# Two-layer transformer trunk with gated FFNs and three-branch token mixing

A Trainium2 kernel in Tile, and a series of changes to it. Each change is traced through the code, then its result is given.

The kernel runs two layers of FFN, mixing and FFN over 256 tokens of width 1024. Weights stream through five `raw` slots, nearly in the order of `plan()`; ScalarE and VectorE split most tiles into a `hi` and a `lo` part, and TensorE adds three matmuls per product of such parts into banks of PSUM, most of them `acc` tiles. Some 512-column blocks of an FFN replace eight quarter products by seven (`Seven`): `sums` and `more` prepare the weight sums, and `run` forms the products. Activations, their transposed splits and some temporaries share the tags `s8` (seven slots) and `y` (three). The four loads of `h` and the calls `u.first(k)` from `k` = 1 on wait in the list `opening`, one entry of which is issued after each 512-column chunk of the first weight tiles; data dependencies and slot releases, tracked in traced order, order the engines.

## The inputs

The reference program's inputs, by name, type and shape:

~~~text
x: float32 [1, 256, 1024]
positions: int32 [1, 256]
ffn1_norm: float32 [2, 1024]
ffn1_w_gate: float32 [2, 1024, 2816]
ffn1_w_up: float32 [2, 1024, 2816]
ffn1_w_down: float32 [2, 2816, 1024]
mix_norm: float32 [2, 1024]
w_in: float32 [2, 1024, 5536]
mla_q_norm: float32 [2, 256]
mla_w_uq: float32 [2, 256, 768]
mla_kv_norm: float32 [2, 128]
mla_w_ukv: float32 [2, 128, 1024]
diff_lambda_q1: float32 [2, 32]
diff_lambda_k1: float32 [2, 32]
diff_lambda_q2: float32 [2, 32]
diff_lambda_k2: float32 [2, 32]
diff_subln: float32 [2, 64]
pool_w: float32 [2, 4, 128, 128]
pool_b: float32 [2, 4, 128]
pool_scale: float32 [2, 512]
w_branch: float32 [2, 3, 512, 1024]
w_out: float32 [2, 1024, 1024]
ffn2_norm: float32 [2, 1024]
ffn2_w_gate: float32 [2, 1024, 2816]
ffn2_w_up: float32 [2, 1024, 2816]
ffn2_w_down: float32 [2, 2816, 1024]
final_norm: float32 [1024]
~~~

## The kernel

This version passes the check below. Parts that the changes do not touch are left out, as marked.

~~~python
import math
from contextlib import ExitStack
import numpy as np
import concourse.bass as bass
import concourse.tile as tile
from concourse import mybir
from concourse.masks import make_identity
from concourse._compat import with_exitstack
F32 = mybir.dt.float32
F32R = mybir.dt.float32r
I32 = mybir.dt.int32
BF16 = mybir.dt.bfloat16
AF = mybir.ActivationFunctionType
ALU = mybir.AluOpType
AX = mybir.AxisListType
P = 128
D = 1024
S = 256
DEPTH = 2
DFF = 2816
EPS = 1e-6
KD = D // P
KF = DFF // P
NH = 8
ROPE_HALF = 16
MLA_SCALE = 96.0 ** -0.5
DIFF_SCALE = 32.0 ** -0.5
NEG = -1e30
def sevens(layer, pre):
    return (2048,) if (layer, pre) == (0, "ffn1") else (1024, 2048)
C_CQ, C_DQ, C_DK, C_DV, C_P, C_G = 0, 416, 928, 1440, 1952, 2464
SM_F1, SM_MX, SM_F2, SM_QN, SM_KVN, SM_SUB, SM_PB, SM_PS, SM_N = 0, 8, 16, 24, 26, 27, 28, 32, 36
SM_INV = SM_N * DEPTH
SM_RC = SM_INV + ROPE_HALF
SM_DS = SM_RC + 64
SM_SL = SM_DS + 4
SM_W = SM_SL + NH
def plan():
    tiles = []
    def add(name, layer, k, nk, c, nc_):
        tiles.append((name, layer, k, nk, c, nc_))
    def ffn(layer, pre):
        for c in range(0, 2 * DFF, 1024):
            blocks = range(c, min(c + 1024, 2 * DFF), 512)
            order = [(b, k) for k in (0, 4) for b in blocks] if c == 0 else [(b, k) for b in blocks for k in (0, 4)]
            if c // 2 in sevens(layer, pre):
                order = [(c, 0), (c + 512, 0), (c + 512, 4), (c, 4)]
            for b, k in order:
                add(f"{pre}_gu", layer, k, 4, b, 512)
        for half in range(2):
            for k in range(0, KF, 4):
                add(f"{pre}_w_down", layer, k, min(4, KF - k), half * 512, 512)
    for l in range(DEPTH):
        ffn(l, "ffn1")
        for c, n in ((C_CQ, 416), (C_P, 512), (C_DQ, 512)):
            for k in (0, 4):
# ... lines 57 to 73 left out
        ffn(l, "ffn2")
    return tiles
@with_exitstack
def trunk(ctx, tc, x, xt, positions, wall, small, lamrow, fnorm, out):
# ... lines 78 to 82 left out
    const = ctx.enter_context(tc.tile_pool(name="const", bufs=1))
    wp = ctx.enter_context(tc.tile_pool(name="wp", bufs=3))
    s8 = ctx.enter_context(tc.tile_pool(name="s8", bufs=1))
    tp = ctx.enter_context(tc.tile_pool(name="tp", bufs=2))
    sp = ctx.enter_context(tc.tile_pool(name="sp", bufs=4))
    pa = ctx.enter_context(tc.tile_pool(name="pa", bufs=4, space=bass.MemoryType.PSUM))
    pt = ctx.enter_context(tc.tile_pool(name="pt", bufs=3, space=bass.MemoryType.PSUM))
    po = ctx.enter_context(tc.tile_pool(name="po", bufs=1, space=bass.MemoryType.PSUM))
    def acc():
        return pa.tile([P, 512], F32, tag="acc", name="acc")
    def trp():
        return pt.tile([P, 512], F32, tag="tr", name="tr")
    def big(shape, dt, name):
        return s8.tile(shape, dt, tag="s8", name=name, bufs=7)
    def big2(shape, dt, name):
        return s8.tile(shape, dt, tag="y", name=name, bufs=3)
    h = const.tile([P, 2, D], F32, name="h")
    ident = const.tile([P, P], F32, name="ident")
    sm = const.tile([P, SM_W], F32, name="sm")
    mhalf = const.tile([P, 16], F32, name="mhalf")
    nc.scalar.dma_start(out=sm, in_=small)
    xT = s8.tile([P, KD, S], F32, tag="s8", name="xT", bufs=7)
    idle = const.tile([P, 256], BF16, name="idle")
    nc.vector.memset(idle, 0.0)
    ps_idle = trp()
    def idling(n):
        for i in range(n):
            nc.tensor.matmul(ps_idle[:, :256], lhsT=idle[:, :P], rhs=idle, start=True, stop=True)
    idling(24)
    make_identity(nc, ident)
    nc.vector.memset(mhalf, -0.5)
    def col(l, at, n=1):
        return sm[:, l * SM_N + at:l * SM_N + at + n]
    def wsrc(spec):
        _, _, _, nk, _, n = spec
        return wall[offs[spec]:offs[spec] + P * nk * n].rearrange("(p k n) -> p k n", p=P, k=nk)
    RAWS = 5
    latest = [None]
    def wraw(spec):
        latest[0] = spec
        raw = wp.tile([P, spec[3], spec[5]], F32, tag="raw", name="raw", bufs=RAWS)
        nc.sync.dma_start(out=raw, in_=wsrc(spec))
        return raw
    opening = []
    order_of = {t: i for i, t in enumerate(plan())}
    pending_splits = {}
    def wsplit(spec):
        if spec not in pending_splits:
            pending_splits[spec] = wsplit_now(spec)
        return pending_splits.pop(spec)
    def ahead():
        i = order_of[latest[0]] + 1
        if i < len(order_of):
            spec = plan()[i]
            pending_splits[spec] = wsplit_now(spec)
    def wsplit_now(spec):
        latest[0] = spec
        _, _, _, nk, _, n = spec
        raw = wp.tile([P, nk, n], F32, tag="raw", name="raw", bufs=RAWS)
        hi = wp.tile([P, nk, n], F32R, tag="hi", name="hi")
        lo = wp.tile([P, nk, n], F32R, tag="lo", name="lo")
        first = offs[spec] < 6 * P * 2048
        fl = lambda a: a.rearrange("p k n -> p (k n)")
        rawf, hif, lof = fl(raw), fl(hi), fl(lo)
        def split(ks):
            nc.scalar.copy(out=hif[:, ks], in_=rawf[:, ks])
            nc.vector.tensor_tensor(out=lof[:, ks], in0=rawf[:, ks], in1=hif[:, ks].bitcast(F32), op=ALU.subtract)
        if first:
            for k in range(nk):
                nc.sync.dma_start(out=raw[:, k], in_=wsrc(spec)[:, k])
                split(slice(k * n, (k + 1) * n))
                if opening:
                    opening.pop(0)()
            return hi, lo
        nc.sync.dma_start(out=raw, in_=wsrc(spec))
        step = nk * n // (1 if spec[0].startswith("ffn") else 2)
        for k in range(0, nk * n, step):
            split(slice(k, k + step))
        return hi, lo
    def mm3(ps, lh, ll, rh, rl, start, stop):
        nc.tensor.matmul(ps, lhsT=lh, rhs=rh, start=start, stop=False)
        nc.tensor.matmul(ps, lhsT=lh, rhs=rl, start=False, stop=False)
        nc.tensor.matmul(ps, lhsT=ll, rhs=rh, start=False, stop=stop)
    flat = lambda a: a.rearrange("p k n -> p (k n)")
    def parts(x):
        hi = wp.tile([P, 4, 512], F32R, tag="hi", name="hi")
        lo = wp.tile([P, 4, 512], F32R, tag="lo", name="lo")
        nc.scalar.copy(out=flat(hi), in_=flat(x))
        nc.vector.tensor_tensor(out=flat(lo), in0=flat(x), in1=flat(hi).bitcast(F32), op=ALU.subtract)
        return hi, lo
    class Seven:
        def __init__(self, xh, xl):
            self.xh, self.xl = xh, xl
            self.sh = None
        def stream(self, uh, ul):
            uf = big2([P, KD, S], F32, "uf")
            f = lambda a: a.rearrange("p k s -> p (k s)")
            nc.vector.tensor_tensor(out=f(uf), in0=f(uh).bitcast(F32), in1=f(ul).bitcast(F32), op=ALU.add)
            sf = big2([P, 4, 4, P], F32, "sf")
            a = lambda i, j: uf[:, 4 * j:4 * j + 4, i * P:(i + 1) * P]
            for dst, x, y, op in ((0, a(1, 0), a(1, 1), ALU.add), (1, sf[:, 0], a(0, 0), ALU.subtract),
                                  (2, a(0, 0), a(1, 0), ALU.subtract), (3, a(0, 1), sf[:, 1], ALU.subtract)):
                nc.vector.tensor_tensor(out=sf[:, dst], in0=x, in1=y, op=op)
            self.sh = big([P, 4, 4, P], F32R, "sh")
            self.sl = big([P, 4, 4, P], F32R, "sl")
            g = lambda x: x.rearrange("p s k q -> p (s k q)")
            nc.scalar.copy(out=g(self.sh), in_=g(sf))
            nc.vector.tensor_tensor(out=g(self.sl), in0=g(sf), in1=g(self.sh).bitcast(F32), op=ALU.subtract)
        def sums(self, specs):
            s11, s12, s22, self.s21 = specs
            self.b12, self.b11, self.b22 = wraw(s12), wraw(s11), wraw(s22)
            self.t1 = big2([P, 4, 512], F32, "t1")
            self.t2 = big([P, 4, 512], F32, "t2")
            sub = lambda o, x, y: nc.vector.tensor_tensor(out=flat(o), in0=flat(x), in1=flat(y), op=ALU.subtract)
            sub(self.t1, self.b12, self.b11)
            sub(self.t2, self.b22, self.t1)
            sub(self.b12, self.b22, self.b12)
            self.p1 = parts(self.b11)
        def more(self):
            self.b21 = wraw(self.s21)
            self.p5 = parts(self.t1)
        def product(self, ps, s, w, onto=False):
            for k in range(4):
                if isinstance(s, tuple):
                    tk = slice(s[0] * P, (s[0] + 1) * P)
                    xh, xl = self.xh(4 * s[1] + k)[:, tk], self.xl(4 * s[1] + k)[:, tk]
                else:
                    xh, xl = self.sh[:, s, k], self.sl[:, s, k]
                wh, wl = w[0][:, k, :], w[1][:, k, :]
                for n, (x, y) in enumerate(((xh, wh), (xh, wl), (xl, wh))):
                    nc.tensor.matmul(ps, lhsT=x, rhs=y, start=not onto and k == 0 and n == 0, stop=k == 3 and n == 2,
                                     skip_group_check=onto)
        def run(self, between):
            add = lambda o, x, y: nc.vector.tensor_tensor(out=o, in0=x, in1=y, op=ALU.add)
            tile_ = lambda name: tp.tile([P, 512], F32, tag="U", name=name, bufs=4)
            a = acc()
            self.product(a, (0, 0), self.p1)
            m1 = tile_("m1")
            nc.scalar.copy(out=m1, in_=a)
            p6 = parts(self.t2)
            d = acc()
            self.product(d, 0, self.p5)
            m5 = tile_("m5")
            nc.scalar.copy(out=m5, in_=d)
            nc.vector.tensor_tensor(out=flat(self.t1), in0=flat(self.b21), in1=flat(self.t2), op=ALU.subtract)
            between()
            p7 = parts(self.b12)
            b = acc()
            self.product(b, 1, p6)
            p2 = parts(self.b21)
            add(m1, b, m1)
            c = acc()
            self.product(c, 2, p7)
            p3 = parts(self.b22)
            u3 = tile_("u3")
            add(u3, c, m1)
            self.product(a, (0, 1), p2, True)
            p4 = parts(self.t1)
            add(m5, u3, m5)
            self.product(d, 3, p3, True)
            self.product(c, (1, 1), p4, True)
            ahead()
            c12 = tile_("c12")
            add(c12, d, m1)
            add(m1, c, m1)
            return (a, c12), (m1, m5)
    def gemm_tokens(specs, xh, xl, n, before=None, tail=1, early=None):
        ps = [acc(), acc()]
        last = specs[-1][2] + specs[-1][3] - 1
        parts = [[s] for s in specs[:-tail]] + [specs[-tail:]]
        for part in parts:
            w = [(s[2] + j, hi[:, j, :], lo[:, j, :]) for s in part for hi, lo in (wsplit(s),) for j in range(s[3])]
            if before and part is parts[-1]:
                before()
            if early and part is parts[0]:
                early()
            order = [(k, wh, wl, t) for k, wh, wl in w for t in range(2)]
            if part is parts[-1]:
                order.sort(key=lambda o: o[3])
            for k, wh, wl, t in order:
                tk = slice(t * P, (t + 1) * P)
                mm3(ps[t][:, :n], xh(k)[:, tk], xl(k)[:, tk], wh, wl, k == 0, k == last)
        return ps
    def rsqrt_mean(dst, src, n):
        nc.vector.tensor_scalar(out=dst, in0=src, scalar1=1.0 / n, scalar2=EPS, op0=ALU.mult, op1=ALU.add)
        nc.gpsimd.tensor_tensor(out=dst, in0=dst, in1=mhalf[:, :dst.shape[1]], op=ALU.pow)
    class Norm:
        def __init__(self, l, at):
            self.l, self.at = l, at
            self.hi = big([P, KD, S], F32R, "uhi")
            self.lo = big([P, KD, S], F32R, "ulo")
            self.ss = sp.tile([P, 2, 2], F32, tag="ss", name="ss", bufs=2)
        def half(self, n):
            for j in range(2):
# ... lines 277 to 283 left out
                for i in range(2):
                    k = n * 4 + j * 2 + i
                    g = col(self.l, self.at + k)
                    src = ps[:, i * S:(i + 1) * S]
                    nc.scalar.activation(out=self.hi[:, k, :], in_=src, func=AF.Identity, scale=g)
# ... lines 289 to 291 left out
            self.squares(n)
        def first(self, k):
            g = col(self.l, self.at + k)
            nc.sync.dma_start(out=xT[:, k, :], in_=xt[k * P:(k + 1) * P])
            nc.vector.tensor_scalar(out=self.hi[:, k, :], in0=xT[:, k, :], scalar1=g, scalar2=None, op0=ALU.mult)
            nc.vector.scalar_tensor_tensor(out=self.lo[:, k, :], in0=xT[:, k, :], scalar=g,
                                           in1=self.hi[:, k, :].bitcast(F32), op0=ALU.mult, op1=ALU.subtract)
        def squares(self, n):
            for t in range(2):
                sq = tp.tile([P, 512], F32, tag="C", name="sq")
                nc.scalar.activation(out=sq, in_=h[:, t, n * 512:(n + 1) * 512], func=AF.Square,
                                     accum_out=self.ss[:, n, t:t + 1])
        def factor(self):
            self.r = sp.tile([P, 2], F32, tag="r", name="r", bufs=2)
            nc.vector.tensor_tensor(out=self.r, in0=self.ss[:, 0, :], in1=self.ss[:, 1, :], op=ALU.add)
            rsqrt_mean(self.r, self.r, D)
        def row(self):
            dg = tp.tile([P, 2, P], F32, tag="C", name="dg")
            for t in range(2):
                nc.vector.tensor_scalar(out=dg[:, t, :], in0=ident, scalar1=self.r[:, t:t + 1], scalar2=None, op0=ALU.mult)
            prb = trp()
            nc.tensor.matmul(prb[:, :S], lhsT=ones, rhs=dg.rearrange("p t q -> p (t q)"), start=True, stop=True)
            rb = tp.tile([P, S], F32, tag="rb", name="rb", bufs=1)
            nc.vector.tensor_copy(out=rb, in_=prb[:, :S])
            return rb
        def xh(self, k):
            return self.hi[:, k, :]
        def xl(self, k):
            return self.lo[:, k, :]
    def split_evac(hi, lo, src, scale=None):
        if scale is None:
            nc.scalar.copy(out=hi, in_=src)
            nc.vector.tensor_tensor(out=lo, in0=src, in1=hi.bitcast(F32), op=ALU.subtract)
        else:
            nc.scalar.activation(out=hi, in_=src, func=AF.Identity, scale=scale)
            nc.vector.scalar_tensor_tensor(out=lo, in0=src, scalar=scale, in1=hi.bitcast(F32),
                                           op0=ALU.mult, op1=ALU.subtract)
    def ffn(l, pre, u, following, midway=None):
        ghi, glo = [], []
        opened = bool(opening)
        def turned(c, g):
            for j in range(0, g[0].shape[1] // P, 2):
                ptr = trp()
                for i in range(2):
                    for t in range(2):
                        nc.tensor.transpose(out=ptr[:, (i * 2 + t) * P:(i * 2 + t + 1) * P],
                                            in_=g[t][:, (j + i) * P:(j + i + 1) * P], identity=ident)
                k = c // P + j
                if k % 8 == 0:
                    ghi.append(big([P, 8, S], F32R, "ghi"))
                    glo.append(big2([P, 8, S], F32R, "glo"))
                split_evac(ghi[k // 8][:, k % 8:k % 8 + 2, :].rearrange("p k s -> p (k s)"),
                           glo[k // 8][:, k % 8:k % 8 + 2, :].rearrange("p k s -> p (k s)"), ptr)
        pending = None
        for c in range(0, DFF, 512):
            n = min(512, DFF - c)
            if c == 1024 and midway:
                midway(g[0][:, :2])
            spec = lambda b, k: (f"{pre}_gu", l, k, 4, b, 512)
            if c == 0:
                ps = [[b() for _ in range(2)] for b in (acc, trp)]
                for k0 in (0, 4):
                    for m in range(2):
                        wh, wl = wsplit(spec(m * 512, k0))
                        for k in range(4):
                            for t in range(2):
                                tk = slice(t * P, (t + 1) * P)
                                mm3(ps[m][t], u.xh(k0 + k)[:, tk], u.xl(k0 + k)[:, tk], wh[:, k, :], wl[:, k, :],
                                    k0 + k == 0, k0 + k == KD - 1)
                if opened:
                    u.squares(0)
                    u.squares(1)
                u.factor()
                seven = Seven(u.xh, u.xl)
                if sevens(l, pre)[0] == 1024:
                    seven.stream(u.hi, u.lo)
            elif c in sevens(l, pre):
                rows = seven.run(lambda: turned(*pending))
                ps = [[rows[t][m] for t in range(2)] for m in range(2)]
            elif n == 512:
                ps = []
                for m in range(2):
                    ps.append(gemm_tokens([spec(2 * c + m * 512, k) for k in (0, 4)], u.xh, u.xl, 512))
                    if m == 0:
                        turned(*pending)
                        if c == 512 and not seven.sh:
                            seven.stream(u.hi, u.lo)
                    elif c + 512 in sevens(l, pre):
                        at = 2 * c + 1024
                        seven.sums([spec(at, 0), spec(at + 512, 0), spec(at + 512, 4), spec(at, 4)])
            else:
                both = gemm_tokens([spec(2 * c, k) for k in (0, 4)], u.xh, u.xl, 512, lambda: turned(*pending))
                ps = [[b[:, m * n:(m + 1) * n] for b in both] for m in range(2)]
            if c + 512 in sevens(l, pre):
                seven.more()
            elif c not in sevens(l, pre):
                ahead()
            g = []
            for t in range(2):
                r = u.r[:, t:t + 1]
                sg = tp.tile([P, n], F32, tag="B", name="sg")
                nc.scalar.activation(out=sg, in_=ps[0][t], func=AF.Silu, scale=r)
                gt = tp.tile([P, n], F32, tag="A", name="g", bufs=4)
                nc.vector.scalar_tensor_tensor(out=gt, in0=ps[1][t], scalar=r, in1=sg, op0=ALU.mult, op1=ALU.mult)
                g.append(gt)
            pending = c, g
        nxt = following() if following else None
        for half in range(2):
            pd = gemm_tokens([(f"{pre}_w_down", l, k, min(4, KF - k), half * 512, 512) for k in range(0, KF, 4)],
                             lambda k: ghi[k // 8][:, k % 8, :], lambda k: glo[k // 8][:, k % 8, :], 512,
                             tail=1 if nxt else 2, early=(lambda: turned(*pending)) if half == 0 else None)
            for t in range(2):
                hs = h[:, t, half * 512:(half + 1) * 512]
                nc.vector.scalar_tensor_tensor(out=hs, in0=pd[t], scalar=0.5, in1=hs, op0=ALU.mult, op1=ALU.add)
            if nxt:
                nxt.half(half)
            elif l == DEPTH - 1 and pre == "ffn2":
                last_half(half)
        return nxt
    cosk = const.tile([P, 2, ROPE_HALF], F32, name="cosk")
    sink = const.tile([P, 2, ROPE_HALF], F32, name="sink")
    cosq = const.tile([P, 2, ROPE_HALF], F32, name="cosq")
    sinq = const.tile([P, 2, ROPE_HALF], F32, name="sinq")
    mask = const.tile([P, S], F32, name="mask")
    ndist = const.tile([P, 2, S], F32, name="ndist")
    neglam = const.tile([P, DEPTH], F32, name="neglam")
    subc = const.tile([P, DEPTH], F32, name="subc")
    groups = [(0, range(p, NH, 2), P) for p in range(2)]
    groups += [(1, range(p + 4 * j, p + 4 * j + 4, 2), S) for j in range(2) for p in range(2)]
    def tables(after):
        pi = sp.tile([P, 2], I32, tag="pi", name="pi", bufs=1)
        pr = tp.tile([P, S], I32, tag="C", name="pr")
# ... lines 424 to 428 left out
        ci = sp.tile([P, 2, 2], I32, tag="ci", name="ci", bufs=1)
        cf = sp.tile([P, 2, 2], F32, tag="cf", name="cf", bufs=1)
        ri = tp.tile([P, 2, S], I32, tag="C", name="ri")
        rf = tp.tile([P, 2, S], F32, tag="B", name="rf")
# ... lines 433 to 449 left out
        pf = sp.tile([P, 2], F32, tag="pf", name="pf", bufs=1)
        nc.vector.tensor_copy(out=pf, in_=pi)
        ang = sp.tile([P, 2, ROPE_HALF], F32, tag="ang", name="ang", bufs=1)
        kk = sp.tile([P, 2, ROPE_HALF], F32, tag="kk", name="kk", bufs=1)
# ... lines 454 to 460 left out
        for bits in (5, 13, 21, 40):
            c = math.floor(rest * 2.0 ** bits) / 2.0 ** bits if bits < 40 else rest
            rest -= c
            nc.vector.scalar_tensor_tensor(out=ang, in0=kk, scalar=-c, in1=ang, op0=ALU.mult, op1=ALU.add)
# ... lines 465 to 472 left out
        lr = tp.tile([P, DEPTH, 4, 32], F32, tag="C", name="lr")
        nc.scalar.dma_start(out=lr.rearrange("p l f d -> p (l f d)"), in_=lamrow.broadcast_to([P, DEPTH * P]))
        lpr = tp.tile([P, DEPTH, 2, 32], F32, tag="C", name="lpr")
        nc.vector.tensor_tensor(out=lpr, in0=lr[:, :, 0::2, :], in1=lr[:, :, 1::2, :], op=ALU.mult)
        le = sp.tile([P, DEPTH, 2], F32, tag="le", name="le", bufs=1)
# ... lines 478 to 484 left out
    def rope(eng, dst1, dst2, x1, x2, cos, sin, shape, out_shape=None):
        tmp = [sp.tile(shape, F32, tag="rt", name="rt", bufs=4) for _ in range(4)]
        eng.tensor_tensor(out=tmp[0], in0=x1, in1=cos, op=ALU.mult)
        eng.tensor_tensor(out=tmp[1], in0=x2, in1=sin, op=ALU.mult)
        eng.tensor_tensor(out=tmp[2], in0=x2, in1=cos, op=ALU.mult)
        eng.tensor_tensor(out=tmp[3], in0=x1, in1=sin, op=ALU.mult)
        b = [t.broadcast_to(out_shape) if out_shape else t for t in tmp]
        eng.tensor_tensor(out=dst1, in0=b[0], in1=b[1], op=ALU.subtract)
        eng.tensor_tensor(out=dst2, in0=b[2], in1=b[3], op=ALU.add)
    def mixing(l, u, following):
        wi = lambda c, n: [("w_in", l, k, 4, c, n) for k in (0, 4)]
        ps = gemm_tokens(wi(C_CQ, 416), u.xh, u.xl, 416)
        u.factor()
        rb = u.row()
        sq2 = sp.tile([P, 2, 2], F32, tag="sq2", name="sq2", bufs=2)
        r2 = sp.tile([P, 2], F32, tag="r2", name="r2", bufs=2)
        nc.vector.tensor_tensor(out=r2, in0=u.r, in1=u.r, op=ALU.mult)
        for t in range(2):
            for i, (a, b) in enumerate(((0, 256), (256, 384))):
                sq = tp.tile([P, 512], F32, tag="C", name="sq")
# ... lines 505 to 512 left out
        for t in range(2):
            nc.vector.tensor_scalar(out=sq2[:, t, :], in0=sq2[:, t, :], scalar1=u.r[:, t:t + 1], scalar2=None, op0=ALU.mult)
            c = tp.tile([P, 512], F32, tag="B", name="c")
            nc.vector.tensor_scalar(out=c[:, :256], in0=ps[t][:, :256], scalar1=sq2[:, t, 0:1], scalar2=None, op0=ALU.mult)
            nc.vector.tensor_scalar(out=c[:, 256:384], in0=ps[t][:, 256:384], scalar1=sq2[:, t, 1:2], scalar2=None, op0=ALU.mult)
            kr = sp.tile([P, 32], F32, tag="kr", name="kr", bufs=2)
# ... lines 519 to 522 left out
        cTh = tp.tile([P, 3, S], F32R, tag="cTh", name="cTh", bufs=1)
        cTl = tp.tile([P, 3, S], F32R, tag="cTl", name="cTl", bufs=1)
# ... lines 525 to 532 left out
        def gemm_dims(c, evac):
            w = [wsplit(spec) for spec in wi(c, 512)]
            for j in range(2):
                ps = acc()
                for i in range(2):
                    m = j * 2 + i
                    for k in range(KD):
                        wh, wl = w[k // 4]
                        mm3(ps[:, i * S:(i + 1) * S], wh[:, k % 4, m * P:(m + 1) * P], wl[:, k % 4, m * P:(m + 1) * P],
                            u.xh(k), u.xl(k), k == 0, k == KD - 1)
                evac(j, ps.rearrange("p (i s) -> p i s", i=2))
        def scaled(dst, const_):
            def evac(j, ps):
                for i in range(2):
                    nc.vector.scalar_tensor_tensor(out=dst[:, j * 2 + i, :], in0=ps[:, i, :], scalar=const_(j * 2 + i), in1=rb,
                                                   op0=ALU.mult, op1=ALU.mult)
            return evac
        yT = {}
        gemm_dims(C_P, scaled(pT, lambda j: 1.0))
# ... lines 552 to 568 left out
        for t in range(2):
            cb = cosq[:, t:t + 1, :].broadcast_to([P, 4, 16])
            sb = sinq[:, t:t + 1, :].broadcast_to([P, 4, 16])
            for j in range(2):
# ... lines 573 to 577 left out
                qn = tp.tile([P, 4, 96], F32, tag="qn", name="qn", bufs=4)
                qns.append((t, j, qn))
                qr = sp.tile([P, 4, 32], F32, tag="qr", name="qr", bufs=2)
# ... lines 581 to 602 left out
        def scores_mla(g):
            qt, hds, nk = groups[g]
            ps = trp()
            for i, hd in enumerate(hds):
                nc.tensor.matmul(ps[:, i * nk:(i + 1) * nk], lhsT=qT[:, hd, qt * P:(qt + 1) * P], rhs=kT[:, hd, :nk],
                                 start=True, stop=True)
            return ps
        def scores_diff(g):
            qt, hds, nk = groups[g]
            ps = [trp(), trp()]
            for i, hd in enumerate(hds):
                for m in range(2):
                    a = ((hd % 2) * 2 + m) * 32
                    nc.tensor.matmul(ps[m][:, i * nk:(i + 1) * nk], lhsT=dqT[a:a + 32, hd // 2, qt * P:(qt + 1) * P],
                                     rhs=dkT[a:a + 32, hd // 2, :nk], start=True, stop=True)
            return ps
        def softmax(g, ps, bias, sums, slope):
            qt, hds, nk = groups[g]
            nh = len(hds)
            e = tp.tile([P, 512], F32, tag="A", name="e", bufs=4)
            mx = sp.tile([P, 4], F32, tag="mx", name="mx")
# ... lines 624 to 635 left out
        def attend(g, e, v, o):
# ... lines 637 to 640 left out
            eT = tp.tile([P, 512], F32, tag="C", name="eT")
# ... lines 642 to 648 left out
        def heads(ap):
            return ap.rearrange("p (h d) -> p h d", h=NH)
        def over64(ap):
            return ap.rearrange("p (h o) -> p h o", o=1).broadcast_to([P, NH, 64])
        def finish(branch, qt, o1, scale):
            y = yT[branch]
            ptr = trp()
            for j in range(4):
                nc.tensor.transpose(out=ptr[:, j * P:(j + 1) * P], in_=o1[:, j * P:(j + 1) * P], identity=ident)
            split_evac(y[:, 0, :, qt * P:(qt + 1) * P], y[:, 1, :, qt * P:(qt + 1) * P],
                       ptr.rearrange("p (j q) -> p j q", j=4), scale)
        def normalised(o, sums):
            rs = sp.tile([P, NH], F32, tag="rs", name="rs")
            nc.vector.reciprocal(out=rs, in_=sums)
            o1 = tp.tile([P, 512], F32, tag="B", name="o1")
            nc.vector.tensor_tensor(out=heads(o1), in0=heads(o), in1=over64(rs), op=ALU.mult)
            return o1
        yT[0] = big2([P, 2, 4, S], F32R, "y0")
        late = []
        for qt in range(2):
            o = po.tile([P, 512], F32, tag="o", name="o")
            sums = sp.tile([P, NH], F32, tag="sum", name="sums")
            for g in range(6):
# ... lines 672 to 674 left out
                hs = slice(hds[0], hds[-1] + 1, 2)
                e = softmax(g, scores_mla(g), mask[:, S - nk:], sums[:, hs], False)
                attend(g, e, v8[:, 0], o)
            late.append((0, qt, normalised(o, sums), None))
            if qt == 1:
                finish(*late.pop(0))
        gemm_dims(C_DK, scaled(dkT, lambda j: 1.0))
        ps = gemm_tokens(wi(C_DV, 512), u.xh, u.xl, 512)
        for t in range(2):
# ... lines 684 to 702 left out
        for j in range(2):
            ps = acc()
            for i in range(2):
                g = 2 * j + i
                nc.tensor.matmul(ps[:, i * S:(i + 1) * S], lhsT=pw[:, g, :], rhs=pT[:, g, :], start=True, stop=True)
            y = tp.tile([P, 2, S], F32, tag="C", name="yp")
            for i in range(2):
# ... lines 710 to 714 left out
        for qt in range(2):
            o = po.tile([P, 512], F32, tag="o", name="o")
            s0 = sp.tile([P, NH], F32, tag="sum", name="s0")
            s1 = sp.tile([P, NH], F32, tag="sum1", name="s1", bufs=2)
            for g in range(6):
# ... lines 720 to 724 left out
                sc = scores_diff(g)
                e0 = softmax(g, sc[0], bs, s0[:, sl2], True)
                e1 = softmax(g, sc[1], bs, s1[:, sl2], True)
                cf = sp.tile([P, 4], F32, tag="cfd", name="cfd")
                nc.vector.reciprocal(out=cf[:, :nh], in_=s1[:, sl2])
# ... lines 730 to 737 left out
            sq = tp.tile([P, 512], F32, tag="C", name="sq")
            nc.vector.tensor_tensor(out=sq, in0=o1, in1=o1, op=ALU.mult)
            hs = sp.tile([P, NH], F32, tag="hs", name="hs")
# ... lines 741 to 746 left out
        rh = sp.tile([P, 2], F32, tag="rh", name="rh", bufs=2)
# ... lines 748 to 755 left out
        def merged(half):
            for j in range(2):
                ptr = trp()
                for i in range(2):
                    for t in range(2):
                        nc.tensor.transpose(out=ptr[:, (i * 2 + t) * P:(i * 2 + t + 1) * P],
                                            in_=m[:, half, t, (2 * j + i) * P:(2 * j + i + 1) * P], identity=ident)
                split_evac(mT[half][:, 0, 2 * j:2 * j + 2, :].rearrange("p k s -> p (k s)"),
                           mT[half][:, 1, 2 * j:2 * j + 2, :].rearrange("p k s -> p (k s)"), ptr, 0.5)
        m = big([P, 2, 2, 512], F32, "m")
        mT = big([P, 2, 4, S], F32R, "mT0"), big([P, 2, 4, S], F32R, "mT1")
        for half in range(2):
            for n, i in enumerate((2, 0, 1)):
                while n == 2 and late:
                    finish(*late.pop(0))
                ps = gemm_tokens([(f"w_branch{i}", l, 0, 4, half * 512, 512)],
                                 lambda k: yT[i][:, 0, k, :], lambda k: yT[i][:, 1, k, :], 512)
                if half and n == 0:
                    merged(0)
                for t in range(2):
# ... lines 776 to 779 left out
                    else:
                        tmp = tp.tile([P, 512], F32, tag="C", name="tmp")
# ... lines 782 to 784 left out
        for half in range(2):
            ps = gemm_tokens([("w_out", l, k, 4, half * 512, 512) for k in (0, 4)],
                             lambda k: mT[k // 4][:, 0, k % 4, :], lambda k: mT[k // 4][:, 1, k % 4, :], 512,
                             (lambda: merged(1)) if half == 0 else None)
            for t in range(2):
                hs = h[:, t, half * 512:(half + 1) * 512]
                nc.vector.tensor_tensor(out=hs, in0=ps[t], in1=hs, op=ALU.add)
            nxt.half(half)
        return nxt
    ones = const.tile([P, P], F32, name="ones")
    nc.vector.memset(ones, 1.0)
    hf = {}
    def last_half(n):
        if n == 0:
            hf["fn"] = big([P, D], F32, "fn")
            nc.scalar.dma_start(out=hf["fn"], in_=fnorm.broadcast_to([P, D]))
            hf["ss"] = sp.tile([P, 2, 2], F32, tag="ss", name="ss", bufs=2)
            hf["o"] = big([P, 2, D], F32, "of")
            hf["r"] = sp.tile([P, 2], F32, tag="r", name="r", bufs=2)
        ss, o, r = hf["ss"], hf["o"], hf["r"]
        ns = slice(n * 512, (n + 1) * 512)
        for t in range(2):
            sq = tp.tile([P, 512], F32, tag="C", name="sq")
            nc.scalar.activation(out=sq, in_=h[:, t, ns], func=AF.Square, accum_out=ss[:, n, t:t + 1])
            rt, s_ = r[:, t:t + 1], ss[:, n, t:t + 1]
            nc.vector.tensor_tensor(out=o[:, t, ns], in0=h[:, t, ns], in1=hf["fn"][:, ns], op=ALU.mult)
            if n == 0:
                nc.vector.tensor_scalar(out=rt, in0=s_, scalar1=1.0 / D, scalar2=EPS, op0=ALU.mult, op1=ALU.add)
                continue
            nc.vector.scalar_tensor_tensor(out=rt, in0=s_, scalar=1.0 / D, in1=rt, op0=ALU.mult, op1=ALU.add)
            nc.gpsimd.tensor_tensor(out=rt, in0=rt, in1=mhalf[:, :1], op=ALU.pow)
            nc.vector.tensor_scalar(out=o[:, t, :512], in0=o[:, t, :512], scalar1=rt, scalar2=None, op0=ALU.mult)
            nc.sync.dma_start(out=out[t * P:(t + 1) * P, :512], in_=o[:, t, :512])
            nc.scalar.activation(out=o[:, t, 512:], in_=o[:, t, 512:], func=AF.Identity, scale=rt)
            nc.scalar.dma_start(out=out[t * P:(t + 1) * P, 512:], in_=o[:, t, 512:])
    u = Norm(0, SM_F1)
    u.first(0)
    opening += [lambda k=k: u.first(k) for k in range(1, KD)] + [lambda: None] * 5
    opening += [lambda t=t, n=n: nc.sync.dma_start(out=h[:, t, n * 512:(n + 1) * 512],
                                                   in_=x[t * P:(t + 1) * P, n * 512:(n + 1) * 512])
                for n in range(2) for t in range(2)]
    for l in range(DEPTH):
        u = ffn(l, "ffn1", u, lambda: Norm(l, SM_MX), tables if l == 0 else None)
        u = mixing(l, u, lambda: Norm(l, SM_F2))
        u = ffn(l, "ffn2", u, (lambda: Norm(l + 1, SM_F1)) if l + 1 < DEPTH else None)
def packed_weights(inputs):
    arrays = {k: inputs[k] for k in ("ffn1_w_down", "w_in", "mla_w_uq", "w_out", "ffn2_w_down")}
    for pre in ("ffn1", "ffn2"):
        w = [inputs[f"{pre}_w_{n}"] for n in ("gate", "up")]
        arrays[f"{pre}_gu"] = np.concatenate([m[:, :, c:c + 512] for c in range(0, DFF, 512) for m in w], axis=2)
    ukv = inputs["mla_w_ukv"].reshape(DEPTH, P, NH, 2, 64)
    arrays["ukv"] = ukv.transpose(0, 1, 3, 2, 4).reshape(DEPTH, P, 1024)
    arrays["pool"] = inputs["pool_w"].reshape(DEPTH, 4 * P, P)
    for i in range(3):
        arrays[f"w_branch{i}"] = inputs["w_branch"][:, i]
    parts = []
    for name, l, k, nk, c, n in plan():
        block = arrays[name][l, k * P:(k + nk) * P, c:c + n]
        parts.append(block.reshape(nk, P, n).transpose(1, 0, 2).reshape(-1))
    return np.concatenate(parts)
def packed_small(inputs):
    small = np.zeros((P, SM_W), np.float32)
    for l in range(DEPTH):
        b = l * SM_N
        for at, name in ((SM_F1, "ffn1_norm"), (SM_MX, "mix_norm"), (SM_F2, "ffn2_norm"), (SM_QN, "mla_q_norm"),
                         (SM_KVN, "mla_kv_norm"), (SM_PB, "pool_b"), (SM_PS, "pool_scale")):
            v = inputs[name][l].reshape(-1, P)
            small[:, b + at:b + at + v.shape[0]] = v.T
        small[:64, b + SM_SUB] = inputs["diff_subln"][l]
        small[64:, b + SM_SUB] = inputs["diff_subln"][l]
# ... lines 855 to 859 left out
    for g in range(4):
        small[:, SM_RC + g * 16:SM_RC + (g + 1) * 16] = np.float32(1) / np.minimum(np.arange(16) + 1, 2 << g).astype(np.float32)
    return small
def kernel(**inputs):
    import concourse.bacc as bacc
# ... lines 865 to 876 left out
    aps = [nc.dram_tensor(k, a.shape, mybir.dt.from_np(a.dtype), kind="ExternalInput").ap() for k, a in arrays.items()]
    out = nc.dram_tensor("out", (S, D), F32, kind="ExternalOutput").ap()
    with tile.TileContext(nc) as tc:
        trunk(tc, *aps, out)
    r = run_bass_kernel_spmd(nc, [arrays], core_ids=[0])
    return r.results[0]["out"].reshape(1, S, D)
~~~

## The check

Each version is built for the chip and then run in the instruction-level simulator with its race detector on. The run must end, and the outputs must be finite and agree with the reference within bounds. A version can fail by a data race (a PSUM bank conflict among them), a semaphore race, a deadlock, NaN or inf, wrong values, a read of memory that it has not written, or a refusal by the build. The simulator fills memory that was never written with NaN and refuses most reads of bytes that still belong to an earlier tile. Tile gives a tile its slot at its first write; tiles of one tag take their slots in the order in which the code first writes them, while other ready work may be reordered; a deadlock over slots is found when the kernel is built.

## Change 1, to the kernel above

~~~diff
--- before.py
+++ after.py
@@ -197,8 +197,8 @@
             sub(self.t1, self.b12, self.b11)
             sub(self.t2, self.b22, self.t1)
             sub(self.b12, self.b22, self.b12)
+        def more(self):
             self.p1 = parts(self.b11)
-        def more(self):
             self.b21 = wraw(self.s21)
             self.p5 = parts(self.t1)
         def product(self, ps, s, w, onto=False):
@@ -219,33 +219,33 @@
             self.product(a, (0, 0), self.p1)
             m1 = tile_("m1")
             nc.scalar.copy(out=m1, in_=a)
-            p6 = parts(self.t2)
+            p2 = parts(self.b21)
             d = acc()
             self.product(d, 0, self.p5)
             m5 = tile_("m5")
             nc.scalar.copy(out=m5, in_=d)
+            between()
+            p6 = parts(self.t2)
+            self.product(a, (0, 1), p2, True)
             nc.vector.tensor_tensor(out=flat(self.t1), in0=flat(self.b21), in1=flat(self.t2), op=ALU.subtract)
-            between()
-            p7 = parts(self.b12)
+            p3 = parts(self.b22)
             b = acc()
             self.product(b, 1, p6)
-            p2 = parts(self.b21)
+            u2 = tile_("u2")
+            add(u2, b, m1)
+            p4 = parts(self.t1)
+            self.product(d, 3, p3, True)
+            p7 = parts(self.b12)
+            c = acc()
+            self.product(c, (1, 1), p4)
+            add(u2, d, u2)
+            self.product(b, 2, p7, True)
+            ahead()
+            c21 = tile_("c21")
             add(m1, b, m1)
-            c = acc()
-            self.product(c, 2, p7)
-            p3 = parts(self.b22)
-            u3 = tile_("u3")
-            add(u3, c, m1)
-            self.product(a, (0, 1), p2, True)
-            p4 = parts(self.t1)
-            add(m5, u3, m5)
-            self.product(d, 3, p3, True)
-            self.product(c, (1, 1), p4, True)
-            ahead()
-            c12 = tile_("c12")
-            add(c12, d, m1)
-            add(m1, c, m1)
-            return (a, c12), (m1, m5)
+            add(m5, m1, m5)
+            add(c21, c, m1)
+            return (a, u2), (c21, m5)
     def gemm_tokens(specs, xh, xl, n, before=None, tail=1, early=None):
         ps = [acc(), acc()]
         last = specs[-1][2] + specs[-1][3] - 1
@@ -370,6 +370,11 @@
                 ps = [[rows[t][m] for t in range(2)] for m in range(2)]
             elif n == 512:
                 ps = []
+                if c + 512 in sevens(l, pre):
+                    at = 2 * c + 1024
+                    last = latest[0]
+                    seven.sums([spec(at, 0), spec(at + 512, 0), spec(at + 512, 4), spec(at, 4)])
+                    latest[0] = last
                 for m in range(2):
                     ps.append(gemm_tokens([spec(2 * c + m * 512, k) for k in (0, 4)], u.xh, u.xl, 512))
                     if m == 0:
~~~

The change reorders the products and sums in `run`, moves `parts(self.b11)` from `sums` to `more`, and adds a `seven.sums` call before the `m` loop while the later one stays. Two things are to be checked: whether `a`, `b`, `c` and `d` hold the intended partial sums at every read, and whether both `seven.sums` calls find `raw`, `y` and `s8` slots that come free.

`nc.scalar.copy(out=m1, in_=a)` reads P1 from `a` before `self.product(a, (0, 1), p2, True)` adds P2. `d` holds P5 when `m5` copies it and P5+P3 at `add(u2, d, u2)`. `b` holds P6 at `add(u2, b, m1)` and P6+P7 at `add(m1, b, m1)`; `c` holds P4 alone. The four `acc` tiles are four 2 KiB banks, and the Trainium skill, "PSUM — Partial Sum Buffer", says written bits stay set until a starting matmul covers that bank, so `onto` adds. The return is P1+P2, P1+P6+P5+P3, then U3+P4 and U3+P5 with U3 = P1+P6+P7: the four blocks.

With `p1` made in `more`, the first `seven.sums` leaves nothing to read later; its `raw`, `t1` and `t2` tiles end with its three `sub` calls. The second call's three `raw` tiles plus `b21` make four of five. At `c` = 1536 `y` holds two `glo` and `t1`, three of three; `s8` holds `hi`, `lo`, `sh`, `sl`, two `ghi` and `t2`, seven of seven. `run` ends `t1` and `t2` before `c` = 2560 opens the third `glo` and `ghi`. Of the three `hi`/`lo` pairs, `p6`, `p3`, `p4`, `p7` and the tile of `ahead()` take those of `p1`, `p5`, `p2`, `p6` and `p3` in turn, whose products are printed earlier.

Verdict: it passes the check.

Result: the version passed the check.

## Change 2, on top of change 1

~~~diff
--- before.py
+++ after.py
@@ -381,9 +381,6 @@
                         turned(*pending)
                         if c == 512 and not seven.sh:
                             seven.stream(u.hi, u.lo)
-                    elif c + 512 in sevens(l, pre):
-                        at = 2 * c + 1024
-                        seven.sums([spec(at, 0), spec(at + 512, 0), spec(at + 512, 4), spec(at, 4)])
             else:
                 both = gemm_tokens([spec(2 * c, k) for k in (0, 4)], u.xh, u.xl, 512, lambda: turned(*pending))
                 ps = [[b[:, m * n:(m + 1) * n] for b in both] for m in range(2)]
@@ -824,7 +821,7 @@
             nc.scalar.dma_start(out=out[t * P:(t + 1) * P, 512:], in_=o[:, t, 512:])
     u = Norm(0, SM_F1)
     u.first(0)
-    opening += [lambda k=k: u.first(k) for k in range(1, KD)] + [lambda: None] * 5
+    opening += [lambda: None] + [lambda k=k: u.first(k) for k in range(1, KD)] + [lambda: None] * 7
     opening += [lambda t=t, n=n: nc.sync.dma_start(out=h[:, t, n * 512:(n + 1) * 512],
                                                    in_=x[t * P:(t + 1) * P, n * 512:(n + 1) * 512])
                 for n in range(2) for t in range(2)]
~~~

The change removes the `seven.sums` call inside the `m` loop, leaving the one before it, and lengthens `opening` with one empty entry in front and seven in place of five in the middle. Two things are to be checked: whether every load of `h` is popped from `opening` before `u.squares` reads `h`, and whether `latest` names the right tile when `ahead` runs after the single `seven.sums`.

In the first FFN the pass `c == 0` calls `wh, wl = wsplit(spec(m * 512, k0))` four times. Those are the first four tiles, below `6 * P * 2048`, with `nk` = 4, so `opening.pop(0)()` runs 16 times before `u.squares(0)`. The list now holds 1 + 7 + 7 + 4 = 19 entries. The first 15 are empty entries and `u.first(k)` calls; the 16th loads `h[:, 0, 0:512]`. The other three loads stay in the list until `ahead()` splits the fifth tile, printed after the squares.

`squares(0)` reads `h[:, t, n * 512:(n + 1) * 512]` for both `t`. At `t` = 0 the load stands in front of it. At `t` = 1 it reads `h[:, 1, 0:512]`, which no traced instruction has written; a load traced later cannot order an earlier read.

`latest` is restored after `seven.sums`, moves on with each `wsplit_now` in `gemm_tokens`, and is set to `self.s21` by `more`. That is the last tile of the block in `plan()`, so `ahead` names the right one. The fault is the read of `h`.

Verdict: it reads memory that it has not written, or goes out of bounds.

Result: the version read memory that it had not written, or went out of bounds.

~~~text
RuntimeError: Attempt to read data for sbuf tensor h_79 (id: 6) accessed memory that's uninitialized
~~~

## Change 3, on top of change 1

~~~diff
--- before.py
+++ after.py
@@ -27,7 +27,7 @@
 DIFF_SCALE = 32.0 ** -0.5
 NEG = -1e30
 def sevens(layer, pre):
-    return (2048,) if (layer, pre) == (0, "ffn1") else (1024, 2048)
+    return (2048,) if (layer, pre) == (0, "ffn1") else (1536,)
 C_CQ, C_DQ, C_DK, C_DV, C_P, C_G = 0, 416, 928, 1440, 1952, 2464
 SM_F1, SM_MX, SM_F2, SM_QN, SM_KVN, SM_SUB, SM_PB, SM_PS, SM_N = 0, 8, 16, 24, 26, 27, 28, 32, 36
 SM_INV = SM_N * DEPTH
@@ -197,8 +197,8 @@
             sub(self.t1, self.b12, self.b11)
             sub(self.t2, self.b22, self.t1)
             sub(self.b12, self.b22, self.b12)
+            self.p1 = parts(self.b11)
         def more(self):
-            self.p1 = parts(self.b11)
             self.b21 = wraw(self.s21)
             self.p5 = parts(self.t1)
         def product(self, ps, s, w, onto=False):
@@ -381,9 +381,6 @@
                         turned(*pending)
                         if c == 512 and not seven.sh:
                             seven.stream(u.hi, u.lo)
-                    elif c + 512 in sevens(l, pre):
-                        at = 2 * c + 1024
-                        seven.sums([spec(at, 0), spec(at + 512, 0), spec(at + 512, 4), spec(at, 4)])
             else:
                 both = gemm_tokens([spec(2 * c, k) for k in (0, 4)], u.xh, u.xl, 512, lambda: turned(*pending))
                 ps = [[b[:, m * n:(m + 1) * n] for b in both] for m in range(2)]
@@ -824,7 +821,7 @@
             nc.scalar.dma_start(out=out[t * P:(t + 1) * P, 512:], in_=o[:, t, 512:])
     u = Norm(0, SM_F1)
     u.first(0)
-    opening += [lambda k=k: u.first(k) for k in range(1, KD)] + [lambda: None] * 5
+    opening += [lambda: None] + [lambda k=k: u.first(k) for k in range(1, KD)] + [lambda: None] * 4
     opening += [lambda t=t, n=n: nc.sync.dma_start(out=h[:, t, n * 512:(n + 1) * 512],
                                                    in_=x[t * P:(t + 1) * P, n * 512:(n + 1) * 512])
                 for n in range(2) for t in range(2)]
~~~

The change uses one seven-product block at 1536 outside the first FFN, moves `parts(self.b11)` back into `sums`, drops the later `seven.sums` call and shifts `opening` by one entry. Two things are to be checked: whether the `hi` and `lo` slots suffice while `p1` lives across the `gemm_tokens` calls, and whether `opening` is emptied before `u.squares` reads `h`.

`self.p1 = parts(self.b11)` in `sums` writes one `hi`/`lo` pair, which `self.product(a, (0, 0), self.p1)` in `run` reads last. When it is written, `ahead()` of the preceding pass has left one pair pending: two of three slots. `gemm_tokens` with `tail=1` issues the matmuls of one tile before it calls `wsplit` for the next, so the three further splits and then `p5` take turns on the two slots that `p1` does not hold, each freed by matmuls printed earlier. None of those matmuls waits for `p1`.

For a block at 1536, `between()` turns the columns of `c` = 1024 and opens a second `glo` and `ghi` while `t1` and `t2` live. `y` then holds two `glo` and `t1`, three of three; `s8` holds `hi`, `lo`, `sh`, `sl`, two `ghi` and `t2`, seven of seven.

`opening` has 1 + 7 + 4 + 4 = 16 entries. The four tiles of `c == 0` pop 4 × 4 = 16 before `u.squares(0)`, so the last four pops issue all four loads of `h` in front of their reader.

Verdict: it passes the check.

Result: the version passed the check.

## Change 4, to the kernel above

~~~diff
--- before.py
+++ after.py
@@ -197,8 +197,8 @@
             sub(self.t1, self.b12, self.b11)
             sub(self.t2, self.b22, self.t1)
             sub(self.b12, self.b22, self.b12)
+        def more(self):
             self.p1 = parts(self.b11)
-        def more(self):
             self.b21 = wraw(self.s21)
             self.p5 = parts(self.t1)
         def product(self, ps, s, w, onto=False):
@@ -370,15 +370,17 @@
                 ps = [[rows[t][m] for t in range(2)] for m in range(2)]
             elif n == 512:
                 ps = []
+                if c + 512 in sevens(l, pre):
+                    at = 2 * c + 1024
+                    last = latest[0]
+                    seven.sums([spec(at, 0), spec(at + 512, 0), spec(at + 512, 4), spec(at, 4)])
+                    latest[0] = last
                 for m in range(2):
                     ps.append(gemm_tokens([spec(2 * c + m * 512, k) for k in (0, 4)], u.xh, u.xl, 512))
                     if m == 0:
                         turned(*pending)
                         if c == 512 and not seven.sh:
                             seven.stream(u.hi, u.lo)
-                    elif c + 512 in sevens(l, pre):
-                        at = 2 * c + 1024
-                        seven.sums([spec(at, 0), spec(at + 512, 0), spec(at + 512, 4), spec(at, 4)])
             else:
                 both = gemm_tokens([spec(2 * c, k) for k in (0, 4)], u.xh, u.xl, 512, lambda: turned(*pending))
                 ps = [[b[:, m * n:(m + 1) * n] for b in both] for m in range(2)]
@@ -819,7 +821,7 @@
             nc.scalar.dma_start(out=out[t * P:(t + 1) * P, 512:], in_=o[:, t, 512:])
     u = Norm(0, SM_F1)
     u.first(0)
-    opening += [lambda k=k: u.first(k) for k in range(1, KD)] + [lambda: None] * 5
+    opening += [lambda: None] + [lambda k=k: u.first(k) for k in range(1, KD)] + [lambda: None] * 4
     opening += [lambda t=t, n=n: nc.sync.dma_start(out=h[:, t, n * 512:(n + 1) * 512],
                                                    in_=x[t * P:(t + 1) * P, n * 512:(n + 1) * 512])
                 for n in range(2) for t in range(2)]
~~~

The change moves the `seven.sums` call ahead of the `m` loop with `latest` restored, moves `parts(self.b11)` into `more`, and shifts `opening` by one empty entry. Two things are to be checked: whether every `u.first(k)` and load of `h` in `opening` precedes its readers, and whether five `raw` slots suffice while `b12`, `b11` and `b22` stay live across the `gemm_tokens` calls.

`opening` now lists one empty entry, `u.first(1)` to `u.first(7)`, four empty entries and four loads: 16. Tile one pops the empty entry and `u.first(1)` to `u.first(3)`; with the direct `u.first(0)`, `u.xh(0)` to `u.xh(3)` are written before the matmuls of `k0` = 0. Tile two pops `u.first(4)` to `u.first(7)`, ahead of the matmuls of `k0` = 4. Tile three pops the four empty entries and tile four the four loads, and `u.squares(0)` is printed after all four tiles. Every reader has its writer in front of it.

`seven.sums` takes three `raw` slots for `b12`, `b11` and `b22`, and two remain. The tile that `ahead()` split earlier has already been read out of its `raw` slot. The two `gemm_tokens` calls need three more `raw` tiles, each free once the `nc.scalar.copy` and subtraction of its own split have read it, and neither reads a tile of `sums`. `more` adds `b21`, the fourth. In `run`, `p7`, `p2` and `p3` read out `b12`, `b21` and `b22` before `ahead()` asks for its slot. Five suffice. `t1` and `t2`, now written before `turned` opens the second `glo` and `ghi` at `c` = 1536, fill `y` and `s8` with the same three and seven tiles as before.

Verdict: it passes the check.

Result: the version passed the check.

## Change 5, on top of change 3

~~~diff
--- before.py
+++ after.py
@@ -27,7 +27,7 @@
 DIFF_SCALE = 32.0 ** -0.5
 NEG = -1e30
 def sevens(layer, pre):
-    return (2048,) if (layer, pre) == (0, "ffn1") else (1536,)
+    return (2048,) if (layer, pre) == (0, "ffn1") else (1024, 2048)
 C_CQ, C_DQ, C_DK, C_DV, C_P, C_G = 0, 416, 928, 1440, 1952, 2464
 SM_F1, SM_MX, SM_F2, SM_QN, SM_KVN, SM_SUB, SM_PB, SM_PS, SM_N = 0, 8, 16, 24, 26, 27, 28, 32, 36
 SM_INV = SM_N * DEPTH
@@ -197,8 +197,8 @@
             sub(self.t1, self.b12, self.b11)
             sub(self.t2, self.b22, self.t1)
             sub(self.b12, self.b22, self.b12)
+        def more(self):
             self.p1 = parts(self.b11)
-        def more(self):
             self.b21 = wraw(self.s21)
             self.p5 = parts(self.t1)
         def product(self, ps, s, w, onto=False):
~~~

The change returns the later FFNs to seven-product blocks at 1024 and 2048 and moves `parts(self.b11)` from `sums` to `more`. Two things are to be checked: whether `t1` and `t2`, written before `turned` opens new `glo` and `ghi` tiles, leave enough `y` and `s8` slots, and whether the `raw` slots suffice with `b11` live until `more`.

In the later FFNs `seven.stream` runs at `c == 0`, and its `uf` and `sf` are read out there, so `y` is empty when `sums` writes `t1` at `c` = 512. `turned` then opens the first `glo`: two of three. `s8` holds `hi`, `lo`, `sh`, `sl`, `t2` and the first `ghi`: six of seven. `run` reads `t2` last in the subtraction into `t1`, and `t1` last in `p4 = parts(self.t1)`. At `c` = 1536 new `t1` and `t2` precede the second `glo` and `ghi`, giving three of three and seven of seven. `between()` at 2048 turns `k` = 12 and 14, which opens no new `glo` or `ghi`, and the third pair opens at `c` = 2560, after `run` has ended `t1`, `t2`, `sh` and `sl`. Layer 0's first FFN has the same counts from 1536 on.

`b12`, `b11` and `b22` hold three `raw` slots across both `gemm_tokens` calls. Three further weight tiles pass through the other two, each freed by its own split. `more` reads `b11` into `p1` and then loads `b21`: four tiles, five slots.

Verdict: it passes the check.

Result: the version passed the check.

## Change 6, on top of change 3

~~~diff
--- before.py
+++ after.py
@@ -197,8 +197,8 @@
             sub(self.t1, self.b12, self.b11)
             sub(self.t2, self.b22, self.t1)
             sub(self.b12, self.b22, self.b12)
+        def more(self):
             self.p1 = parts(self.b11)
-        def more(self):
             self.b21 = wraw(self.s21)
             self.p5 = parts(self.t1)
         def product(self, ps, s, w, onto=False):
@@ -821,7 +821,7 @@
             nc.scalar.dma_start(out=out[t * P:(t + 1) * P, 512:], in_=o[:, t, 512:])
     u = Norm(0, SM_F1)
     u.first(0)
-    opening += [lambda: None] + [lambda k=k: u.first(k) for k in range(1, KD)] + [lambda: None] * 4
+    opening += [lambda k=k: u.first(k) for k in range(1, KD)] + [lambda: None] * 5
     opening += [lambda t=t, n=n: nc.sync.dma_start(out=h[:, t, n * 512:(n + 1) * 512],
                                                    in_=x[t * P:(t + 1) * P, n * 512:(n + 1) * 512])
                 for n in range(2) for t in range(2)]
~~~

The change moves `parts(self.b11)` from `sums` to `more`, and has `opening` start with `u.first(1)`, the empty entry joining those before the loads of `h`. Two things are to be checked: whether `b11` can hold its `raw` slot until `more` without blocking the tiles of `gemm_tokens`, and whether `opening` issues every `u.first(k)` and load of `h` before its readers.

`b11` is read by `sub(self.t1, self.b12, self.b11)` and now last by `self.p1 = parts(self.b11)` in `more`, so `b12`, `b11` and `b22` keep three of the five `raw` slots through both `gemm_tokens` calls. The first weight tile of those calls was split by `ahead()` in the preceding pass and needs no new slot. The other three pass through the two free slots, each released by the copy and subtraction of its own split. Those splits need `hi`/`lo` pairs, which earlier matmuls free; with no `p1` held, all three pairs serve them. Nothing in `gemm_tokens` waits for `more`, and `b21` makes the fourth `raw` tile.

`opening` holds 7 + 5 + 4 = 16 entries. Tile one pops `u.first(1)` to `u.first(4)`, so chunks 0 to 3 are written before the matmuls of `k0` = 0. Tile two pops `u.first(5)` to `u.first(7)` and one empty entry, before `k0` = 4. Tile three pops four empty entries. Tile four pops the four loads of `h`, and `u.squares(0)` follows it in the code.

Verdict: it passes the check.

Result: the version passed the check.

## Change 7, on top of change 3

~~~diff
--- before.py
+++ after.py
@@ -197,8 +197,8 @@
             sub(self.t1, self.b12, self.b11)
             sub(self.t2, self.b22, self.t1)
             sub(self.b12, self.b22, self.b12)
+        def more(self):
             self.p1 = parts(self.b11)
-        def more(self):
             self.b21 = wraw(self.s21)
             self.p5 = parts(self.t1)
         def product(self, ps, s, w, onto=False):
@@ -381,6 +381,9 @@
                         turned(*pending)
                         if c == 512 and not seven.sh:
                             seven.stream(u.hi, u.lo)
+                    elif c + 512 in sevens(l, pre):
+                        at = 2 * c + 1024
+                        seven.sums([spec(at, 0), spec(at + 512, 0), spec(at + 512, 4), spec(at, 4)])
             else:
                 both = gemm_tokens([spec(2 * c, k) for k in (0, 4)], u.xh, u.xl, 512, lambda: turned(*pending))
                 ps = [[b[:, m * n:(m + 1) * n] for b in both] for m in range(2)]
~~~

The change moves `parts(self.b11)` from `sums` to `more` and adds a second `seven.sums` call after the second `gemm_tokens` of the same block. Two things are to be checked: whether the second call's `raw`, `t1` and `t2` tiles get slots that the first call's tiles release, and whether `more` and `run` use one consistent set of operands, with `latest` right for `ahead`.

With `p1` in `more`, the first `seven.sums` writes three `raw` tiles, `t1` and `t2`, and after the loads only its own three `sub` calls touch them; the second call rebinds all these attributes before `more` reads one. All five are released without any later instruction. For the block at 1536 the second call, at `c` = 1024, finds `y` with one `glo`, and `between()` later adds the second: three of three with `t1`. `s8` then has `hi`, `lo`, `sh`, `sl`, two `ghi` and `t2`, seven of seven. For the block at 2048 both `glo` are open before the second call, with the same totals. `raw` reaches `b12`, `b11`, `b22` and `b21`: four of five.

The second call loads `b12` afresh from `wall`, so `sub(self.b12, self.b22, self.b12)` is applied once to the tile that `run` splits as `p7`. `t1` and `t2`, and `p1` and `p5` made in `more`, rest on the tiles of that same call. That call leaves `latest` at `s22`; `more` then loads `self.s21`, the block's last tile in `plan()`, and `ahead()` in `run` takes the tile after it.

Verdict: it passes the check.

Result: the version passed the check.

## Change 8, on top of change 3

~~~diff
--- before.py
+++ after.py
@@ -27,7 +27,7 @@
 DIFF_SCALE = 32.0 ** -0.5
 NEG = -1e30
 def sevens(layer, pre):
-    return (2048,) if (layer, pre) == (0, "ffn1") else (1536,)
+    return (2048,) if (layer, pre) == (0, "ffn1") else (1024, 2048)
 C_CQ, C_DQ, C_DK, C_DV, C_P, C_G = 0, 416, 928, 1440, 1952, 2464
 SM_F1, SM_MX, SM_F2, SM_QN, SM_KVN, SM_SUB, SM_PB, SM_PS, SM_N = 0, 8, 16, 24, 26, 27, 28, 32, 36
 SM_INV = SM_N * DEPTH
@@ -197,8 +197,8 @@
             sub(self.t1, self.b12, self.b11)
             sub(self.t2, self.b22, self.t1)
             sub(self.b12, self.b22, self.b12)
+        def more(self):
             self.p1 = parts(self.b11)
-        def more(self):
             self.b21 = wraw(self.s21)
             self.p5 = parts(self.t1)
         def product(self, ps, s, w, onto=False):
@@ -821,7 +821,8 @@
             nc.scalar.dma_start(out=out[t * P:(t + 1) * P, 512:], in_=o[:, t, 512:])
     u = Norm(0, SM_F1)
     u.first(0)
-    opening += [lambda: None] + [lambda k=k: u.first(k) for k in range(1, KD)] + [lambda: None] * 4
+    opening += [lambda: None] * 2 + [lambda: u.first(1), lambda: (u.first(2), u.first(3))]
+    opening += [lambda k=k: u.first(k) for k in range(4, KD)] + [lambda: None] * 4
     opening += [lambda t=t, n=n: nc.sync.dma_start(out=h[:, t, n * 512:(n + 1) * 512],
                                                    in_=x[t * P:(t + 1) * P, n * 512:(n + 1) * 512])
                 for n in range(2) for t in range(2)]
~~~

The change restores seven-product blocks at 1024 and 2048, moves `parts(self.b11)` into `more`, and regroups `opening` so that one entry issues both `u.first(2)` and `u.first(3)`. Two things are to be checked: whether each `u.first(k)` and load of `h` is popped before its readers are issued, and whether `raw`, `y` and `s8` slots suffice with `seven.sums` ahead of the `m` loop.

`opening` gets two empty entries, `u.first(1)`, the pair `(u.first(2), u.first(3))`, then `u.first(4)` to `u.first(7)`, four empty entries and four loads: 4 + 4 + 4 + 4 = 16. Tile one pops the first four entries inside `wsplit_now`, which returns before the matmuls on `u.xh(0)` to `u.xh(3)` are issued. Tile two pops `u.first(4)` to `u.first(7)`; the matmuls that read them start with tile three. Tile four pops the loads of `h`, and `u.squares(0)` comes after it. Every writer is traced before its reader.

`b12`, `b11` and `b22` take three `raw` slots, and the tiles of `gemm_tokens` pass through the other two, each freed by its own split; `b21` is the fourth. At `c` = 1536, the fullest pass, `t1` joins two `glo` in `y`, three of three. `t2` joins `hi`, `lo`, `sh`, `sl` and two `ghi` in `s8`, seven of seven. `between()` at 2048 opens no new `glo` or `ghi`, and `run` has read out `t1` and `t2` before `turned` opens the third pair at `c` = 2560.

Verdict: it passes the check.

Result: the version passed the check.
